# A change to a kernel

A Trainium2 kernel in raw Bass. Each change is traced through the code before it is run; then its result is given, and at the end why.

## The inputs

From the reference program:

~~~python
D_MODEL = 1024
BATCH = 1
SEQ = 512
DEPTH = 2
N_META = 16
ATT_HEAD_DIM = 64
ATT_HEADS = D_MODEL // ATT_HEAD_DIM
ATT_KV_HEADS = ATT_HEADS // 8
ATT_WIDTH = ATT_HEADS * ATT_HEAD_DIM
ATT_KV_WIDTH = ATT_KV_HEADS * ATT_HEAD_DIM
WINDOW = 128
ATT_BLOCK = 128
ROT_DIM = ATT_HEAD_DIM // 4
ROPE_THETA = 500000.0
M_HEADS = 4
M_V_DIM = D_MODEL // M_HEADS
M_QK_DIM = M_V_DIM // 2
M_WIDTH = M_HEADS * M_V_DIM
M_QK_WIDTH = M_HEADS * M_QK_DIM
CHUNK = 64
CONV_K = 4
MIX_WIDTH = ATT_WIDTH + M_WIDTH
SPLIT_SIZES = (ATT_WIDTH, ATT_KV_WIDTH, ATT_KV_WIDTH, ATT_WIDTH,
               M_QK_WIDTH, M_QK_WIDTH, M_WIDTH, M_HEADS, M_HEADS, M_WIDTH, M_WIDTH)
IN_WIDTH = sum(SPLIT_SIZES)
EPS = 1e-6
NEG = -1e30
N_MEM = 256
NEG_INF = -1e30
Q_BLOCK = 128
DIFF_HEADS = 8
DIFF_QK_DIM = 64
DIFF_V_DIM = 2 * DIFF_QK_DIM
DIFF_QK_WIDTH = 2 * DIFF_HEADS * DIFF_QK_DIM
DIFF_WIDTH = DIFF_HEADS * DIFF_V_DIM
DIL_GROUPS = ((128, 1), (512, 4), (2048, 16))
DIL_HEADS = 4
N_BRANCH = 3
def setup_inputs(seed=0):
    out = dict(first_inputs(seed))
    for name, value in second_inputs(seed + 1).items():
        if name != "x":
            out[name + "_2"] = value
    return out
def setup_inputs(seed=0):
    import zlib
    import numpy as np
    out = dict(_drawn_inputs(seed))
    spreads = {}
    factors = {'norm_g': 6.82,
     'attn_q_norm_g': 8.0,
     'attn_k_norm_g': 8.0,
     'attn_sink': 8.0,
     'mlstm_conv_b': 8.0,
     'mlstm_b_i': 177.5,
     'mlstm_out_norm_g': 8.0,
     'g_norm_2': 4.167,
     'diff_lambda_2': 3.033,
     'g_mem_2': 8.0,
     'g_final_2': 22.687}
    for name, (base, spread) in spreads.items():
        noise = np.random.default_rng([zlib.crc32(name.encode()), seed]).standard_normal(out[name].shape)
        drawn = base * np.exp(spread * noise) if base else spread * noise
        out[name] = __import__('jax').numpy.asarray(drawn.astype(out[name].dtype))
    for name, factor in factors.items():
        out[name] = (out[name] * factor).astype(out[name].dtype)
    return out
~~~

## The kernel

This version passes the check below. Parts that the changes do not touch are left out, as marked.

~~~python
from contextlib import ExitStack
import numpy as np
import concourse.bass as bass
from concourse import mybir
F32 = mybir.dt.float32
BF16 = mybir.dt.bfloat16
F32R = mybir.dt.float32r
ALU = mybir.AluOpType
ACT = mybir.ActivationFunctionType
X = mybir.AxisListType.X
L = 528
ZC = 25720
NM = 16
# ... lines 14 to 42 left out
class Ins:
# ... lines 44 to 46 left out
    def then_inc(self, name, *keys, by=1):
        self.eng.newest = (name, self.eng.sig.n.get(name, 0) + by)
        self.eng.sig.mark(name, (self.eng.newest, *keys), by)
        self.eng.open = False
        if self.real is not None:
            self.real.then_inc(self.eng.sig.sem[name], by)
        return self
class Eng:
    def __init__(self, e, name, sig):
        self.e, self.name, self.sig = e, name, sig
        self.seen, self.open, self.newest = {}, False, None
    def wait_ge(self, *keys):
        for k in keys:
            if self.e is None:
                self.sig.asked.add(k)
            elif self.sig.at[k] is not None:
                name, v = self.sig.at[k]
                if v > self.seen.get(name, 0):
                    self.e.wait_ge(self.sig.sem[name], v)
                    self.seen[name] = v
    def bar(self, name):
# ... lines 68 to 75 left out
    def tensor_tensor(self, o, a, b, op):
        return Ins(self, self.e and self.e.tensor_tensor(o, a, b, op))
# ... lines 78 to 96 left out
    def dma_start(self, o, i):
        return Ins(self, self.e and self.e.dma_start(o, i))
def bars(name):
    return [("bar", name, e) for e in ENGINES]
# ... lines 101 to 136 left out
def sched1():
    units = [[("mv", c, a) for a in range(5)] + [("cv", 2 * c, 0), ("cv", 2 * c + 1, 0)] for c in range(4)]
# ... lines 139 to 164 left out
def stream_plan():
# ... lines 166 to 186 left out
        for st in SCHED2:
# ... lines 188 to 219 left out
def fast_piece(r):
    blk, _, what, x, _ = stream_plan()[r]
    return blk == 2 and what == "in" and x >= 10240
# ... lines 223 to 233 left out
    at, owner, before = {}, [], {}
# ... lines 235 to 237 left out
        waits = []
# ... lines 239 to 256 left out
class Order:
    def __init__(self):
        self.o, self.plan = [], stream_plan()
        self.tasks, self.room, self.at = conversions(), 0, 0
        self.taken = self.converted = self.sq = self.g = self.gr = self.tg = self.sw = self.rot = 0
        self.owed = False
    def put(self, *step):
        self.o.append(step)
        if self.owed and step[0].endswith("ev"):
            self.owed = False
            self.weights()
# ... lines 268 to 275 left out
    def halves(self, n):
        self.room += n
        while self.at < len(self.tasks) and halves_of(self.tasks[self.at]) <= self.room:
            t = self.tasks[self.at]
            self.put(*t)
            self.room -= halves_of(t)
            self.at += 1
            self.converted += 1 if t[0] == "w" else 2 * (t[2] == 6)
# ... lines 284 to 298 left out
    def proj(self, key, nid, T, u, h, last=None):
# ... lines 300 to 306 left out
    def projr(self, key, nid, u, h, k0=0, k1=8):
# ... lines 308 to 367 left out
    def block1(self, l, sums):
        put, nid = self.put, l
        put("bar", ("b1", l))
        st = {"conv": None, "turn": []}
# ... lines 372 to 484 left out
        put("bar", ("att", l))
# ... lines 486 to 489 left out
        put("bar", ("pend", l))
        put("ss0", l)
        put("dex", l, 0)
        for h in range(5):
            if h < 4:
                put("mA", l, h)
            if h < 3:
                if h == 2:
                    put("decload", l, 3)
                put("dex", l, h + 1)
            if h >= 2:
                put("hsc", l, h - 2)
# ... lines 502 to 504 left out
            if h >= 1:
# ... lines 506 to 513 left out
                if h == 4:
                    put("hsc", l, 3)
# ... lines 516 to 530 left out
        add, flush = self.squares(1 + l)
        first = [(self.take(1, l, "out", n, 0), self.take(1, l, "out", n, 1)) for n in range(2)]
        for n in range(8):
            p = first[n] if n < 2 else (self.take(1, l, "out", n, 0), self.take(1, l, "out", n, 1))
# ... lines 535 to 538 left out
            if n == 0:
# ... lines 540 to 543 left out
                put("o1", l, 1, first[1], 0, 8)
# ... lines 545 to 551 left out
            if l == 1 and n == 1:
                put("memprep", 0)
# ... lines 554 to 558 left out
            flush()
            self.norm(2, kv)
        return lambda k: flush() if k == 7 else None
    def block2(self, l):
        put, nid = self.put, 2 + l
# ... lines 564 to 570 stand in the diff
                self.proj(("dqk", l, a), nid, 512, self.unit(2, l, 128 * a), 0, True)
                put("dqkev", l, a)
            elif kind == "v":
                if b == 0:
                    st["u"] = self.unit(2, l, 2048 + 256 * a)
                put("dvmm", l, a, b, st["u"])
# ... lines 577 to 579 left out
            else:
                if a % 2 == 0:
                    st["u"] = self.unit(2, l, 3072 + 128 * a)
                self.proj(("dg", l, a), nid, 512, st["u"], a % 2)
                put("dgev", l, a, self.nsq())
        for x in SCHED2[0]:
            work(*x)
# ... lines 587 to 592 stand in the diff
                work(*x)
            if 0 <= s - 2 < 32:
                put("dB", l, s - 2)
            if 0 <= s - 3 < 32:
                put("dC", l, s - 3, self.nsq())
        put("bar", ("dend", l))
        put("dnorm", l)
        for g in range(3):
            for x, col in enumerate((4096, 5632)):
                for c in range(2):
                    u = self.unit(2, l, col + 512 * g + 256 * c)
# ... lines 604 to 609 stand in the diff
                for h in range(8):
                    put("oT", l, h)
                put("yaspill", l)
                put("bar", ("gend", l))
                put("dtload", l)
# ... lines 615 to 622 left out
            else:
# ... lines 624 to 629 left out
                            self.weights()
                    if x < 2:
                        put("lvp", l, g, x + 2)
                for a in range(4):
# ... lines 634 to 644 stand in the diff
            for h in range(2):
                self.proj(("mq", l, 2 * c + h), nid, 512, u, h)
                put("mqev", l, 2 * c + h)
        def lg(c):
            u = self.unit(2, l, 8704 + 256 * c)
            for h in range(2):
                self.proj(("lg", l, 2 * c + h), nid, 512, u, h)
                put("lgev", l, 2 * c + h, self.nsq(), self.ngr())
        put("lse0", l)
        mq(0)
# ... lines 655 to 663 stand in the diff
            for i in range(4):
                put("pn", l, g, i)
        gr = self.gr
        for x in range(17):
# ... lines 668 to 677 left out
        put("bar", ("eend", l))
# ... lines 679 to 686 left out
        def mg(t):
            if t % 2 == 0:
                st["u"] = self.unit(2, l, 9728 + 128 * t)
            self.proj(("mg", l, t), nid, 512, st["u"], t % 2)
            put("mgev", l, t, self.nsq())
        def gates(bi, c, beside=lambda j: None):
            u = self.unit(2, l, 10240 + 1024 * bi + 256 * c)[0]
            tgs[bi, 2 * c], tgs[bi, 2 * c + 1] = tg = self.ntg(), self.ntg()
            n = self.nsq()
            for j in range(7):
                put("fp", l, bi, c, u, j)
                if j:
                    put("fe", l, bi, c, j - 1, n, *tg)
                    self.halves(1)
                beside(j)
            put("fe", l, bi, c, 6, n, *tg)
            self.halves(2)
        put("fA", l, 1)
        mg(0)
        put("fB", l, 0)
        mg(1)
        put("fC", l, 0)
        put("fA", l, 2)
        mg(2)
        put("fB", l, 1)
# ... lines 712 to 721 stand in the diff
            put("yasp", l, k)
        last = l == 1
        if last:
            put("gbload")
        for c in range(4):
            if c:
                gates(0, c)
# ... lines 729 to 736 left out
            gates(1, c)
# ... lines 738 to 740 left out
            gates(2, c)
# ... lines 742 to 751 left out
            for n in (2 * c, 2 * c + 1):
                p = self.take(2, l, "bm", n)
                for bi in (1, 2):
                    put("br", l, n, bi, p)
                    put("brev", l, n, bi, tgs[bi, n])
# ... lines 757 to 762 stand in the diff
            add, flush = self.squares(3)
        first = []
        for n in range(2):
            first.append(self.take(2, l, "out", n))
            put("o2", l, n, first[n], 0, 6)
        for n in range(8):
            p = first[n] if n < 2 else self.take(2, l, "out", n)
# ... lines 770 to 774 left out
            if not last and n == 1:
                put("memprep", l + 1)
# ... lines 777 to 793 left out
        put("final")
def order():
    m = Order()
    m.put("load")
    m.put("lines")
    m.put("consts")
    add, flush = m.squares(0)
# ... lines 801 to 807 left out
    def first(k):
        add(k)
        if k == 7:
            flush()
    sums = m.block1(0, first)
# ... lines 813 to 817 left out
def program(nc, I, out):
    with ExitStack() as ctx:
# ... lines 820 to 825 left out
        with nc.sbuf_tensor("xT", [128, 8 * L], F32) as XT:
            pass
        xT, xTr = k8(XT[:, :]), k8(sb("xTr", 8 * L, F32R)[:, :])
# ... lines 829 to 832 left out
        with nc.sbuf_tensor("aux", [128, 512], F32) as AUX:
# ... lines 834 to 837 left out
        with nc.sbuf_tensor("cst", [128, S_W + 2 * L], F32) as CR:
# ... lines 839 to 850 left out
        stg = [sb(f"st{i}", 1024)[:, :] for i in range(2)]
        cvh = [sb(f"ch{i}", 1024, F32R)[:, :] for i in range(NCV)]
        cvl = [sb(f"cl{i}", 1024, F32R)[:, :] for i in range(NCV)]
        PS = [ctx.enter_context(nc.psum_tensor(f"ps{i}", [128, 2, 512], F32)) for i in range(4)]
        dline = nc.dram_tensor("bias_lines", (20, LINE), F32, kind="Internal").ap()
        x_dram = nc.dram_tensor("x_spill", (2, 128, 4096), F32, kind="Internal").ap()
# ... lines 857 to 859 left out
        halves = [half_piece(r) for r in range(len(stream_plan()))]
        ring_at, ring_before = weight_ring()
        stage_at, stage_prev = stage_ring()
# ... lines 863 to 876 left out
        def first(l, t):
            return NM if l and t < 8 else 0
# ... lines 879 to 908 left out
        def quarters(u):
            p = [staged(u + h).rearrange("p (k n) -> p k n", k=4) for h in range(2)]
            return p[0][:, :, 0:128], p[0][:, :, 128:256], p[1][:, :, 0:128], p[1][:, :, 128:256]
        S1T = CR[:, 2304:2816].rearrange("p (k n) -> p k n", k=4)
        S2T = AUX[:, :].rearrange("p (k n) -> p k n", k=4)
        def source(u, j):
            a11, a21, a12, a22 = quarters(u)
# ... lines 916 to 923 left out
        xs = z(0, 4096).rearrange("p (a d) -> p a d", a=4)
# ... lines 925 to 1036 left out
        def tensor_program(pe):
# ... lines 1038 to 1063 left out
            def sqp(sid, k, n):
# ... lines 1065 to 1068 left out
                pe.wait_ge(("sqa", sid, k) if sid == 0 or k else ("sqs", sid, 6), ("ones",))
# ... lines 1070 to 1072 left out
            def project(key, T, u, h, last, xof, k0=0, k1=8):
# ... lines 1074 to 1078 left out
                for k in range(k0, k1):
                    wh, wl = (x[:, k % 4, c] for x in piece4(u[k // 4]))
                    xh, xl, there = xof(k)
                    pe.wait_ge(("cl", u[k // 4]), there)
# ... lines 1083 to 1094 left out
            def proj_t(key, ring, nid, n, xof, u, last):
                acquire(key, ring)
                ps = ps1(key)
                for k in range(8):
                    wh, wl = (x[:, k % 4, :] for x in piece4(u[k // 4]))
                    pe.wait_ge(("cl", u[k // 4]), ("hl", nid, 7))
# ... lines 1101 to 1112 left out
            def lvpm(l, g, x, c, r):
                wh, wl = piece4(r)
                pe.wait_ge(("cl", r), ("hph", l, g, x), ("hpl", l, g, x))
# ... lines 1116 to 1140 left out
            def qsum(l, t, n):
# ... lines 1142 to 1253 left out
            def mB(l, h, j, n_):
                key, (o, n) = ("mB", l, h, j), TILES[j]
                acquire(key, "BT" if j % 2 else "BO")
                pe.wait_ge(("ps", l, h), ("mv", l, h), ("mvones", l))
# ... lines 1258 to 1262 left out
            def hn(l, k):
                key = ("hn", l, k)
                acquire(key, "P3" if k % 2 else "P2")
                pe.wait_ge(("hsc", l, k // 2))
# ... lines 1267 to 1271 left out
            def o1(l, n, p, k0, k1):
# ... lines 1273 to 1276 left out
                for k in range(k0, k1):
                    wh, wl = (x[:, k % 8, :] for x in piece8(p[k // 8]))
                    _, yh, yl = y_of(k)
                    pe.wait_ge(("cl", p[k // 8]), ("ys", l, k))
# ... lines 1281 to 1298 left out
            def kvk(l, c, p):
# ... lines 1300 to 1302 left out
                pe.wait_ge(("cl", p), ("meml", l))
# ... lines 1304 to 1307 left out
            def kvv(l, a, x, u):
                key, o = ("kvv", l, a, x), slice(128 * a, 128 * a + 128)
                acquire(key, "BA")
                for k in range(8):
                    wh, wl = (y[:, k % 4, :] for y in piece4(u[k // 4]))
                    pe.wait_ge(("cl", u[k // 4]), ("meml", l))
# ... lines 1314 to 1374 left out
            def eT(l, x, q):
                key, (h, g, is_) = ("eT", l, x), DIL_UNITS[x]
                acquire(key, "BT")
                for i, o, c, w, v in dil_blocks(DIL_UNITS[x]):
                    pe.wait_ge(("pn", l, g, i))
# ... lines 1380 to 1401 left out
            def fB(l, i):
# ... lines 1403 to 1418 left out
            def fp(l, bi, c, u, j):
# ... lines 1420 to 1434 left out
                pe.wait_ge(("cl", u, j))
# ... lines 1436 to 1441 left out
            def br(l, n, bi, p):
# ... lines 1443 to 1446 left out
                for k in range(nk):
                    pe.wait_ge(("cl", p), ("bsrc", l, bi, k))
                    m = mm3(ps1(key), vh[:, k0 + k, :], vl[:, k0 + k, :], sh[:, k, :], sl[:, k, :], k == 0, k == nk - 1)
                m.then_inc("pe_branch", ("full", key), *([("wfree", p)] if bi != 1 else []))
            def o2(l, n, p, k0, k1):
# ... lines 1452 to 1455 left out
                for k in range(k0, k1):
                    pe.wait_ge(("cl", p), ("mgs", l, k))
# ... lines 1458 to 1460 left out
            def turn(n):
                key = ("turn", n)
                acquire(key, "BT")
                pe.wait_ge(("o2e", 1, n))
# ... lines 1465 to 1467 left out
            do = dict(xt=xt, sqp=sqp, proj=proj, projr=projr, mvmm=mvmm, dvmm=dvmm, lvmm=lvmm, lvpm=lvpm, lines=lines, qsum=qsum,
# ... lines 1469 to 1480 left out
        def scalar_program(act):
            def w(r):
                act.wait_ge(("st", r), *ring_before[(r,)])
                act.activation(used(r, conv_of(r)[0]), used(r, staged(r)), ACT.Copy).then_inc("act_whi", ("ch", r))
            def cv(u, j):
                act.wait_ge(*ring_before[u, j])
                act.wait_ge(("st", u + (j > 0)) if j in (0, 2, 5) else ("S", u, j))
                act.activation(product(u, j)[0], source(u, j), ACT.Copy).then_inc("act_whi", ("ch", u, j))
            def tph(l, x):
# ... lines 1490 to 1508 left out
            def xt(k):
                if k % 2:
# ... lines 1511 to 1513 left out
                    act.activation(xT[:, k, 0:16], ps[:, 1, 0:16], ACT.Copy).then_inc(
                        "act_xt", ("free", ("xt", k)), ("xT", k))
            def raw(nid, k):
                act.wait_ge(*([("o1e", 0, k), ("psbfree", 0, 3)] if nid else [("xT", k)]))
                act.activation(RH[k], xT[:, k, :], ACT.Identity, scale=P(f"g1_{nid}", k)).then_inc(
                    "act_raw", ("rawh", nid, k))
            def sqa(sid, k, n):
# ... lines 1521 to 1523 left out
                act.wait_ge(("o1e", sid - 1, k) if sid < 3 else ("o2e", 0, k),
                            *(sqw(n) if k < 2 else [("sqs", sid, min(k, 6) - (k < 7))]))
                act.activation(sq[n % 2][:, 0:L - lo], xT[:, k, lo:L], ACT.Square).then_inc("act_sq", ("sqa", sid, k))
# ... lines 1527 to 1571 left out
            def ropeq(l, t, n):
                act.wait_ge(("qr", l, t), ("full", ("qsum", l, t)))
# ... lines 1574 to 1660 left out
            def dex(l, h):
                act.wait_ge(("decm", l, h), ("g_cc", l))
                for i, (a, n) in enumerate(TILES):
                    e = PSB[h % 3][0:n, roff[i] + a:roff[i] + L]
                    act.activation(e, e, ACT.Exp, bias=CC[0:n, i, h:h + 1]).then_inc("act_decay", ("dex", l, h, i))
# ... lines 1666 to 1686 left out
            def memprep(l):
# ... lines 1688 to 1700 left out
            def dqkev(l, t):
# ... lines 1702 to 1813 left out
            def yasp(l, k):
                act.wait_ge(("ya2", l), *(bars(("eend", l)) if k < 5 else [("full", ("fA", l, 3))]))
                act.activation(YAh[:, k, :], YA2[:, k, :], ACT.Copy).then_inc("act_split", ("yah", l, k))
            def fA(l, i):
                key = ("fA", l, i)
                pv = ps2(key).rearrange("p a (b k) -> p (a b) k", b=2)
                act.wait_ge(("fnm", l, i), *bars(("eend", l)))
# ... lines 1821 to 1827 left out
            def fB(l, i):
                key = ("fB", l, i)
                act.wait_ge(("full", key), *bars(("eend", l)))
# ... lines 1831 to 1862 left out
            do = dict(w=w, sqa=sqa, nrm0=nrm0, nrmh=nrmh, prep=prep, lines=lines, qkev=qkev, qkn=qkn, ropeq=ropeq, swap=swap, xt=xt, raw=raw,
                      vtr=vtr, cvev=cvev, conv=conv, mvev=mvev, agev=agev, m_s=m_s, sA=sA, sB=sB, sC=sC, gr=gr,
                      gra=gra, grt=grt, dex=dex, mB=mB, goev=goev, ggev=ggev, ys=ys, memprep=memprep,
                      memturn=memturn, kvvev=kvvev, dqkev=dqkev, dvev=dvev, dgev=dgev, dA=dA, dB=dB, dC=dC,
                      lqev=lqev, lvev=lvev, lvp=lvp, lS=lS, lse0=lse0, mqev=mqev, lse1=lse1, lgev=lgev, eT=eT,
                      eP=eP, yasp=yasp, fA=fA, fB=fB, mgev=mgev, cv=cv, tph=tph, fe=fe, ybs=ybs, yms=yms, mgs=mgs, turn=turn,
                      osq=osq, bar=act.bar)
            for kind, *a in steps:
                if kind in do:
                    do[kind](*a)
        def vector_program(dve):
            def w(r):
                dve.wait_ge(("ch", r))
# ... lines 1876 to 1895 stand in the diff
                dve.scalar_tensor_tensor(x, x, P(f"g2_{l}", k), rstd[:, 0:512], ALU.mult, ALU.mult).then_inc(
                    "dve_fast", ("tn", l, k))
            def tpc(l, c):
                t2, t3, t1, t4 = TX
                o, a, b = ((t1, t3, t1), (t3, t2, t3), (t2, t2, t1), (t4, t4, t2))[c]
                dve.wait_ge(dve.newest)
                dve.tensor_tensor(o, a, b, ALU.subtract).then_inc("dve_fast", ("tp", l, (2, 1, 0, 3)[c]))
            def tpl(l, x):
                dve.wait_ge(("th", l, x))
                dve.tensor_tensor(TL[x], TX[x], TH[x].bitcast(F32), ALU.subtract).then_inc("dve_fast", ("T", l, x))
            def fe(l, bi, c, e, n, ta, tb):
# ... lines 1907 to 1912 left out
                elif e == 3:
                    dve.wait_ge(("full", key, 3))
                    dve.tensor_tensor(U3, r6, p1, ALU.add).then_inc("dve_fast", ("u3", *key))
                elif e == 4:
                    dve.wait_ge(("full", key, 4), ("u3", *key), *tgw(l, tb))
                    dve.tensor_tensor(h[:, 256:512], r5, U3, ALU.add).then_inc("dve_fast", ("c22", *key))
                elif e == 5:
                    dve.wait_ge(("full", key, 5), *tgw(l, tb))
                    dve.tensor_tensor(h[:, 0:256], r6, p1, ALU.add).then_inc("dve_fast", ("free", key, 1), ("c21", *key))
                elif e == 6:
# ... lines 1923 to 1925 left out
            def load():
# ... lines 1927 to 1930 left out
            def xt(k):
# ... lines 1932 to 1935 left out
                dve.tensor_copy(xT[:, k, 16:L], ps[:, 0, :])
                dve.tensor_copy(xT[:, k, 0:16], ps[:, 1, 0:16]).then_inc("dve_xt", ("free", ("xt", k)), ("xT", k))
            def raw(nid, k):
                dve.wait_ge(("rawh", nid, k), *([("full", ("hn", 0, 7)), ("psbfree", 0, 3)] if nid else []))
                dve.scalar_tensor_tensor(RL[nid][k], xT[:, k, :], P(f"g1_{nid}", k), RH[k].bitcast(F32), ALU.mult,
                                         ALU.subtract).then_inc("dve_raw", ("rawl", nid, k))
# ... lines 1942 to 1957 left out
            def nrm(nid, k):
# ... lines 1959 to 1962 left out
                dve.scalar_tensor_tensor(hnf[:, k, 0:T], xT[:, k, L - T:L], g, rstd[:, 0:T], ALU.mult,
                                         ALU.mult).then_inc("dve_ns", ("ns", nid, k))
            def nrml(nid, k):
                if k % 2 == 0:
                    T = L if nid < 2 else 512
                    dve.wait_ge(("hh", nid, k))
                    dve.tensor_tensor(hl[:, k, 0:T], hnf[:, k, 0:T], hh[:, k, 0:T].bitcast(F32), ALU.subtract).then_inc(
                        "dve_hl", ("hl", nid, k))
            def prep():
# ... lines 1972 to 1984 left out
                dve.tensor_tensor(ifl[:, :], ifs, ifh[:, :].bitcast(F32), ALU.subtract).then_inc("dve_prep")
# ... lines 1986 to 1991 left out
                for l in range(2):
                    dve.scalar_tensor_tensor(P("lam", l), stat[:, 5 + 2 * l:6 + 2 * l], -LAM0[l],
                                             stat[:, 4 + 2 * l:5 + 2 * l], ALU.add, ALU.subtract).then_inc(
                        "dve_prep", *([("tk",)] if l else []))
            def qsum(l, t, n):
                key = ("qsum", l, t)
# ... lines 1998 to 2001 left out
            def rope(l, t, n):
# ... lines 2003 to 2008 left out
            def ropeq(l, t, n):
# ... lines 2010 to 2015 left out
                dve.tensor_tensor(QL[t % 3][:, c], q[:, c], QH[t % 3][:, c].bitcast(F32), ALU.subtract).then_inc(
# ... lines 2017 to 2037 left out
            def vtr(l, g):
                k0, kb = ("vtr0", l), ("vtr", l)
                dve.wait_ge(("v0", l))
                dve.tensor_tensor(VS[64:80, :], ps1(k0)[0:16, 0:128], VS[0:16, :].bitcast(F32), ALU.subtract).then_inc(
                    "dve_v", ("free", k0))
                dve.wait_ge(("vh", l))
                dve.tensor_tensor(VL, ps1(kb).rearrange("p (a d) -> p a d", a=4), VH.bitcast(F32),
                                  ALU.subtract).then_inc("dve_v", ("free", kb), ("v", l))
# ... lines 2046 to 2066 left out
            def m_s(l):
# ... lines 2068 to 2079 left out
                dve.tensor_tensor(P0h, P0h, grow(v2(m0), 16), ALU.subtract).then_inc("dve_meta", ("m_a", l))
                dve.tensor_tensor(v2(e0), sk0, v2(m0), ALU.subtract).then_inc("dve_meta", ("m_b", l))
# ... lines 2082 to 2101 left out
            def sA(l, i):
# ... lines 2103 to 2128 left out
                dve.tensor_tensor(XMr[p][:, :, 32:48], Pb[p][:, :, 0:16], XM[p][:, :, 0:16], ALU.subtract).then_inc(
                    "dve_smax", ("sp", l, i))
            def sB(l, i):
                key, c = ("sB", l, i), 256 if i % 4 == 0 else 512
                dve.wait_ge(("sph", l, i))
                dve.tensor_tensor(PTL[i % 2][:, 0:c], ps2(key)[:, 0, 0:c], PTH[i % 2][:, 0:c].bitcast(F32),
                                  ALU.subtract).then_inc("dve_pt", ("free", key), ("spt", l, i))
            def grf(l, x):
                if x == 0:
                    dve.wait_ge(("g_ln", l))
                    dve.scalar_tensor_tensor(lf, ra, 0.0, rb, ALU.min, ALU.subtract).then_inc("dve_gates")
# ... lines 2140 to 2143 left out
                elif x == 1:
                    dve.tensor_tensor_scan(ra, cst[0:4, S_RS:S_RS + L], lf, 0.0, ALU.mult, ALU.add).then_inc("dve_gates")
                    dve.wait_ge(dve.newest)
                    dve.tensor_tensor(rb, li, ra, ALU.subtract).then_inc("dve_gates", ("g_rb", l))
                elif x < 7:
# ... lines 2149 to 2152 left out
                    dve.tensor_tensor(Rall[i], Rall[i], mr[:, a:L], ALU.subtract).then_inc(
# ... lines 2154 to 2162 left out
            def mA(l, h):
                dve.wait_ge(*bars(("pend", l)))
                for x, (i, a, b) in enumerate(MPARTS):
                    key, n = ("mA", l, h, x), TILES[i][1]
                    e = PSB[h % 3][0:n, roff[i] + a:roff[i] + b]
                    dve.wait_ge(("full", key), ("dex", l, h, i))
# ... lines 2169 to 2184 left out
            def hsc(l, h):
# ... lines 2186 to 2190 left out
                m.then_inc("dve_hsc", ("hsc", l, h))
# ... lines 2192 to 2207 left out
            def ys(l, k):
# ... lines 2209 to 2211 left out
                dve.tensor_tensor(lo[:, o:L], y[:, o:L], hi[:, o:L].bitcast(F32), ALU.subtract).then_inc(
                    "dve_split", ("ys", l, k))
            def o1ev(l, n):
# ... lines 2215 to 2217 left out
                dve.tensor_tensor(x, x, tok(key, OUT_T[l]), ALU.add).then_inc("dve_o1", ("free", key), ("o1e", l, n))
            def sqs(sid, k, ns):
                w, (a, b) = L if sid < 2 else 512, (sq[n % 2] for n in ns)
                dve.wait_ge(("sqa", sid, k), ("sqa", sid, 0) if k == 1 else ("sqs", sid, k - 1))
                dve.tensor_tensor(a[:, 0:w], a[:, 0:w], b[:, 0:w], ALU.add).then_inc("dve_sums", ("sqs", sid, k))
            def memprep(l):
# ... lines 2224 to 2227 left out
            def memturn(l):
# ... lines 2229 to 2237 left out
                dve.tensor_tensor(zr(mem_base[l] + 2048, 2048), z(mem_base[l] + 2048, 2048),
                                  zr(mem_base[l], 2048).bitcast(F32), ALU.subtract).then_inc("dve_mem", ("meml", l))
# ... lines 2240 to 2244 left out
            def dqkev(l, t):
                key, j, m_ = ("dqk", l, t), t % 4, t // 4 % 2
                for e in range(2):
                    (r, other), h = own(e), 2 * j + e
                    free = [("free", key)] if e else []
                    if t < 8:
                        dve.wait_ge(("dqh", l, h, m_))
                        dve.scalar_tensor_tensor(rev(QQl[h % 3][m_][r, :]), blocks(tok(key, 512)[r, :]), 0.125,
                                                 rev(QQ[h % 3][m_][r, :].bitcast(F32)), ALU.mult, ALU.subtract).then_inc(
                            "dve_k", *free, ("dql", l, h, m_))
                    else:
                        kk = KK[h % 3][m_]
                        dve.wait_ge(("dkh", l, h, m_))
                        dve.tensor_tensor(kk[other, :], tok(key, 512)[r, :], kk[r, :].bitcast(F32), ALU.subtract).then_inc(
# ... lines 2259 to 2298 left out
            def dnorm(l):
# ... lines 2300 to 2346 left out
            def lse1(l):
# ... lines 2348 to 2357 left out
                dve.tensor_tensor(LS, LS, M1.unsqueeze(1).to_broadcast([4, 3, 512]), ALU.subtract).then_inc(
# ... lines 2359 to 2376 left out
            def pn(l, g, i):
                if g < 2:
# ... lines 2379 to 2381 left out
                    dve.tensor_tensor(ap, ap, grow(fd[:, x0:x0 + 4], wd), ALU.mult).then_inc("dve_pn", ("pn", l, g, i))
# ... lines 2383 to 2413 left out
            def yasp(l, k):
                dve.wait_ge(("yah", l, k))
                dve.tensor_tensor(YAr[:, k, :], YA2[:, k, :], YAh[:, k, :].bitcast(F32), ALU.subtract).then_inc(
                    "dve_split", ("bsrc", l, 0, k))
            def ybs(l, k):
                dve.wait_ge(("ybh", l, k))
                dve.tensor_tensor(YBr[:, k, :], YB[:, k, :], YBh[:, k, :].bitcast(F32), ALU.subtract).then_inc(
                    "dve_split", ("bsrc", l, 1, k))
            def yms(l, k):
                dve.wait_ge(("ymh", l, k))
                dve.tensor_tensor(YMr[:, k, :], YM[:, k, :], YMh[:, k, :].bitcast(F32), ALU.subtract).then_inc(
                    "dve_split", ("bsrc", l, 2, k))
            def mgs(l, n):
                dve.wait_ge(("mgh", l, n))
                dve.tensor_tensor(MGr[:, n, :], MG[:, n, :], MGh[:, n, :].bitcast(F32), ALU.subtract).then_inc(
# ... lines 2429 to 2438 left out
            def fB(l, i):
                key = ("fB", l, i)
                dve.wait_ge(("full", key), *bars(("eend", l)))
# ... lines 2442 to 2445 left out
            def fC(l, i):
                out_ = ("fC", l, i)
                dve.wait_ge(("full", out_), *bars(("eend", l)))
                dve.tensor_copy(YM[:, :, 128 * i:128 * i + 128], ps1(out_).rearrange("p (h t) -> p h t", h=4)).then_inc(
                    "dve_fB", ("free", out_), ("fym", l, i))
            def mgev(l, t, n):
                key = ("mg", l, t)
                dve.wait_ge(("mgt", l, t), *bars(("eend", l)))
# ... lines 2454 to 2459 left out
            def brev(l, n, bi, tg):
                key, s = ("br", l, n, bi), TG[tg % 4]
                dve.wait_ge(("full", key), ("gt", l, bi, n), *bars(("eend", l)))
# ... lines 2463 to 2465 left out
                    return
                dve.scalar_tensor_tensor(s, s, 1.0, tok(key, 512), ALU.add, ALU.mult).then_inc("dve_br", ("free", key))
                dve.wait_ge(dve.newest, ("mg", l, n, bi - 1))
                dve.tensor_tensor(MG[:, n, :], MG[:, n, :], s, ALU.add).then_inc(
                    "dve_br", ("tgfree", tg), ("mg", l, n, bi))
            def o2ev(l, n):
                key = ("o2", l, n)
                dve.wait_ge(("full", key), ("xl", l, n))
                dve.scalar_tensor_tensor(xT[:, n, 16:L], tok(key, 512), 0.5, xT[:, n, 16:L], ALU.mult, ALU.add).then_inc(
                    "dve_o2", ("free", key), ("o2e", l, n))
            def turn(n):
                if n % 2 == 0:
                    key = ("turn", n)
                    dve.wait_ge(("full", key), ("full", ("br", 1, 7, 0)))
                    dve.tensor_copy(OT2[:, :, 128 * n:128 * n + 128], ps1(key).rearrange("p (a t) -> p a t", a=4)).then_inc(
                        "dve_out", ("free", key), ("ot", n))
            def final():
# ... lines 2483 to 2488 left out
            do = dict(w=w, load=load, sqs=sqs, xt=xt, raw=raw, qkev=qkev, vev=vev, gr=gr, nrm=nrm, nrml=nrml, prep=prep, rope=rope, qsum=qsum, ropeq=ropeq, qkn=qkn, swap=swap, vtr=vtr, conv=conv, agev=agev,
                      m_s=m_s, m_t=m_t, m_o=m_o, sA=sA, sB=sB, grf=grf, grt=grt, ss0=ss0, mA=mA, mB=mB, hsc=hsc,
                      ggev=ggev, hn=hn, ys=ys, o1ev=o1ev, memprep=memprep, memturn=memturn, kvk=kvk, dqkev=dqkev,
                      dvev=dvev, dgev=dgev, dA=dA, dA2=dA2, dnorm=dnorm, oT=oT, lqev=lqev, lvev=lvev, lvp=lvp, lS=lS, lse0=lse0,
                      lse1=lse1, lse2=lse2, pn=pn, lgev=lgev, lgm=lgm, eT=eT, eP=eP, yasp=yasp, ybs=ybs, yms=yms,
                      mgs=mgs, fA=fA, fB=fB, fC=fC, mgev=mgev, cv=cv, tpn=tpn, tpc=tpc, tpl=tpl, fe=fe, ymm=ymm, brev=brev, o2ev=o2ev, turn=turn, final=final,
                      bar=dve.bar)
            for kind, *a in steps:
# ... lines 2497 to 2502 stand in the diff
                    pool.tensor_tensor(sq[n % 2], xT[:, k, :], xT[:, k, :], ALU.mult).then_inc("pool_sq", ("sqa", 0, k))
            def nrml(nid, k):
                if k % 2:
                    T = L if nid < 2 else 512
                    pool.wait_ge(("hh", nid, k))
                    pool.tensor_tensor(hl[:, k, 0:T], hnf[:, k, 0:T], hh[:, k, 0:T].bitcast(F32), ALU.subtract).then_inc(
                        "pool_hl", ("hl", nid, k))
            def load():
                pool.memset(rot_all[:, :], 0.0).then_inc("pool_ones", ("rot0",))
            def rope(l, t, n):
                pool.wait_ge(("rotl", n), ("qks", l, t) if t < 8 else ("qkn", l, t))
                c = slice(first(l, t), L)
                pool.tensor_tensor(QF[t % 3][:, c], QF[t % 3][:, c], COS[:, c], ALU.mult).then_inc("pool_rope", ("ropec", l, t))
            def qsum(l, t, n):
# ... lines 2517 to 2521 left out
            def vz(l):
# ... lines 2523 to 2525 left out
            def mvones(l):
                pool.wait_ge(*bars(("b1", l)), ("full", ("q", l, 1)))
                pool.memset(MV[:, :, :, 256:258], 1.0).then_inc("pool_ones", ("mvones", l))
            def pn(l, g, i):
                if g == 2:
                    x0, ap = 16 * g + 4 * i, PD[g][:, i, :, 0:128]
                    pool.wait_ge(("lfw", l))
                    pool.tensor_tensor(ap, ap, grow(fd[:, x0:x0 + 4], 128), ALU.mult).then_inc("pool_pn", ("pn", l, g, i))
# ... lines 2534 to 2537 left out
            def dqkev(l, t):
# ... lines 2539 to 2546 left out
            def dex(l, h):
# ... lines 2548 to 2552 left out
            def hsc(l, h):
                pool.wait_ge(("mss", l, h, 4))
                rsqrt(ssq[:, :, h], 256, ("hss", l, h))
            def memprep(l):
                pool.wait_ge(("ms0", l))
                rsqrt(sm, 1024, ("memr", l))
            def dnorm(l):
                pool.wait_ge(("dss", l, 31))
                rsqrt(ss, 128, ("dsr", l))
# ... lines 2562 to 2568 stand in the diff
        def sync_program(sp):
# ... lines 2570 to 2579 stand in the diff
                sp.dma_start(used(r, staged(r)), used(r, I["stream"][r])).then_inc(
                    f"d_st{stage_at[r]}", ("st", r), by=16)
            def pieces(done):
                while ahead[0] < NP and (stage_prev[ahead[0]] is None or stage_prev[ahead[0]] in done):
                    piece(ahead[0])
                    ahead[0] += 1
            done = set()
            def w(r):
                done.add(r)
                pieces(done)
            def cv(u, j):
                if j == 3:
# ... lines 2592 to 2602 stand in the diff
                    sp.dma_start(xT[:, k, NM:L], x_dram[l][:, 512 * k:512 * k + 512]).then_inc(
                        "d_xl", ("xl", l, k), by=16)
            def load():
                sp.dma_start(onehot, I["c_onehot"]).then_inc("d_lin", by=16)
                sp.dma_start(z(6144 + LINE, 20, 32), I["rel_bias_2"]).then_inc("d_lin", ("lin",), by=16)
                sp.dma_start(cst[:, 0:128], I["c_main"][:, 0:128]).then_inc("d_x", by=16)
                sp.dma_start(meta, I["meta"]).then_inc("d_x", by=16)
                for a in range(4):
                    sp.dma_start(xs[:, a, :], I["x"][0, 128 * a:128 * a + 128, :]).then_inc("d_x", by=16)
                sp.dma_start(par[:, 0:n_given], I["params"]).then_inc("d_x", ("x",), by=16)
            def consts():
                pieces(done)
                sp.dma_start(ifs, I["w_if"]).then_inc("d_consts", by=16)
                sp.dma_start(cst[:, S_BD:S_W], I["c_main"][:, C_BD:C_J]).then_inc("d_consts", by=16)
                sp.dma_start(masks, I["c_main"][:, C_MA:C_W]).then_inc("d_consts", by=16)
                sp.dma_start(lambdas, I["lambdas"]).then_inc("d_consts", ("consts",), by=16)
            def linest():
                sp.wait_ge(("tk",), *[("lsb", c) for c in range(0, LINE, 512)])
                sp.dma_start(dline, lsb).then_inc("d_line", ("line",), by=16)
            def grf(l, x):
                if x == 7:
                    sp.wait_ge(("g_rall", l))
                    for i, (a, n) in enumerate(TILES):
                        sp.dma_start(decay[l][:, roff[i] + a:roff[i] + L], Rall[i]).then_inc(
                            "d_dec", *([("dec", l)] if i == 4 else []), by=16)
            def gr(l):
                sp.wait_ge(("gz", l))
                sp.dma_start(ra, gz[4:8, :]).then_inc("d_gf", ("gf", l), by=16)
            def rot(l, t, n):
                c = slice(first(l, t), L)
                q, r = QF[t % 3][:, c], ROT[n % 2][:, c]
                sp.wait_ge(("qks", l, t) if t < 8 else ("qkn", l, t), ("rot0",) if n < 2 else ("rotfree", n - 2))
                for b in (0, 64):
                    sp.dma_start(r[b:b + 8, :], q[b + 8:b + 16, :]).then_inc(f"d_rot{n % 2}", by=16)
                    sp.dma_start(r[b + 8:b + 16, :], q[b:b + 8, :]).then_inc(
                        f"d_rot{n % 2}", *([("rotl", n)] if b else []), by=16)
            def decload(l, h):
                sp.wait_ge(("dec", l), *(bars(("att", l)) if h < 3 else [("psbfree", l, 0)]))
                src = bass.AP(tensor=decay.tensor, offset=(4 * l + h) * 1808, ap=[[0, 128], [1, 1808]])
                sp.dma_start(PSB[h % 3], src).then_inc(f"d_decl{h % 3}", ("decl", l, h), by=16)
            def memload(l):
                sp.wait_ge(("full", ("br", 0, 7, 0)) if l else ("psbfree", 1, 3))
                sp.dma_start(mem_in[l], I["mem_2"][0].rearrange("(a p) d -> p a d", p=128)).then_inc(
                    "d_mem", ("mem", l), by=16)
            def bias(off, h, nh, wd):
                return bass.AP(tensor=dline.tensor, offset=h * LINE + off, ap=[[1, 128], [LINE, nh], [1, wd]])
            def gload(l, h):
# ... lines 2650 to 2653 left out
                sp.dma_start(GT[h % 3].rearrange("p (a j) -> p a j", a=1), bias(0, h, 1, 896)).then_inc(
                    f"d_gt{h % 3}", ("gload", l, h), by=16)
# ... lines 2656 to 2658 left out
            def yaspill(l):
                sp.wait_ge(("yar", l))
                for x in range(4):
                    sp.dma_start(ya_dram[l][:, 1024 * x:1024 * x + 1024], z(12288 + 1024 * x, 1024)).then_inc(
                        "d_ya", *([("yas", l)] if x == 3 else []), by=16)
            def dtload(l):
                sp.wait_ge(*bars(("gend", l)))
                l2 = DIFF_LINE + DIL_LINES[0]
                sp.dma_start(DT[:, :, 0:256], bias(DIFF_LINE + 1, 8, 4, 256)).then_inc("d_dt", by=16)
                sp.dma_start(DT[:, :, 256:384], bias(l2 + 1, 12, 4, 128)).then_inc("d_dt", by=16)
                sp.dma_start(DT[:, :, 384:512], bias(l2 + DIL_LINES[1] + 1, 16, 4, 128)).then_inc(
                    "d_dt", ("dt", l), by=16)
            def yaload(l):
                sp.wait_ge(("yas", l), *bars(("eend", l)))
                sp.dma_start(z(14336, 4096), ya_dram[l]).then_inc("d_ya", ("ya2", l), by=16)
            def gbload():
                sp.wait_ge(("full", ("fC", 1, 3)))
                sp.dma_start(gb, I["gf_row"]).then_inc("d_gb", ("gb",), by=16)
            def final():
                for a in range(4):
                    sp.wait_ge(("fo", a))
                    sp.dma_start(out[0, 128 * a:128 * a + 128, :], OT2[:, a, :]).then_inc("d_out", ("out", a), by=16)
                sp.wait_ge(("out", 3))
            do = dict(w=w, cv=cv, xsp=xsp, xld=xld, load=load, rot=rot, grf=grf, decload=decload, consts=consts, linest=linest, gr=gr, memload=memload, gload=gload,
                      dA=dA, yaspill=yaspill, dtload=dtload, yaload=yaload, gbload=gbload, final=final)
            for kind, *a in steps:
                if kind in do:
                    do[kind](*a)
        programs = (("tensor", tensor_program), ("vector", vector_program), ("scalar", scalar_program),
                    ("gpsimd", gpsimd_program), ("sync", sync_program))
        names = dict(tensor="pe", vector="dve", scalar="act", gpsimd="pool", sync="sp")
# ... lines 2690 to 2710 left out
def _stream(g):
    plan = stream_plan()
# ... lines 2713 to 2715 left out
        def put(k0, w, r0, c0):
            k, c = w.shape[0] // 128, v.shape[2]
            v[:, k0:k0 + k, :] = w[:, c0:c0 + c].reshape(k, 128, c).transpose(1, 0, 2)
# ... lines 2719 to 2830 left out
~~~

## The check

Each version is built for the chip and then run in the instruction-level simulator with its race detector on. The run must end, and the outputs must be finite and agree with the reference within bounds. A version can fail by a data race, a semaphore race, a deadlock, NaN or inf, wrong values, a read of memory that it has not written, or a refusal by the build. The simulator fills memory that was never written with NaN and refuses most reads of bytes that still belong to an earlier tile.

## Change 1, to the kernel above

~~~diff
--- before.py
+++ after.py
@@ -564,7 +564,6 @@
         put("bar", ("b2", l))
         for h in range(3):
             put("gload", l, h)
-        put("xsp", l)
         st = {}
         def work(kind, a, b):
             if kind == "qk":
@@ -587,6 +586,8 @@
         for s in range(35):
             if s < 32:
                 put("dA", l, s)
+                if s % 4 == 2:
+                    put("xsp", l, s // 4)
             if 0 <= s - 1 < 32:
                 put("dA2", l, s - 1)
             for x in SCHED2[1 + s] if 1 + s < len(SCHED2) else []:
@@ -604,6 +605,14 @@
                     for h in range(2):
                         self.proj(("lq", l, g, x, 2 * c + h), nid, 512, u, h)
                         put("lqev", l, g, x, 2 * c + h)
+                        y = 4 * x + 2 * c + h
+                        if g == 1:
+                            put("tpn", l, y)
+                        elif g == 2 and y < 4:
+                            put("tpc", l, y)
+                        elif g == 2 and y < 6:
+                            put("tph", l, 5 - y)
+                            put("tpl", l, 5 - y)
                         if g and x and c + h == 1:
                             put("lvp", l, g, c)
             if g == 0:
@@ -634,11 +643,6 @@
                     put("lvev", l, g, 0, a, self.alt())
             for i in range(4):
                 put("lS", l, g, i)
-                if g < 2:
-                    put("tpn", l, 4 * g + i)
-                elif i:
-                    put("tpc", l, i - 1)
-        put("tpc", l, 3)
         put("bar", ("send", l))
         def mq(c):
             u = self.unit(2, l, 9216 + 256 * c)
@@ -655,9 +659,6 @@
         put("lse1", l)
         mq(1)
         put("lse2", l)
-        for x in range(2):
-            put("tph", l, x)
-            put("tpl", l, x)
         for g in range(3):
             if g == 1:
                 lg(0)
@@ -712,10 +713,14 @@
         mg(3)
         put("fC", l, 1)
         put("fA", l, 3)
-        for x in (2, 3):
-            put("tph", l, x)
-            put("tpl", l, x)
-        gates(0, 0, lambda j: put("fB", l, 2) if j == 3 else None)
+        def first(j):
+            if j == 3:
+                put("fB", l, 2)
+            elif j in (1, 2):
+                put("tph", l, j + 1)
+                put("tpl", l, j + 1)
+        self.halves(2)
+        gates(0, 0, first)
         put("fC", l, 2)
         put("fB", l, 3)
         for k in range(5, 8):
@@ -757,6 +762,7 @@
                 self.weights()
                 if c == 3:
                     put("xld", l, 2 * n - 10, 2 * n - 8)
+        self.room -= 2
         for n in (6, 7):
             put("mgs", l, n)
         if not last:
@@ -1876,20 +1882,9 @@
                 hi, lo = (used(r, x) for x in conv_of(r))
                 dve.tensor_tensor(lo, used(r, staged(r)), hi.bitcast(F32), ALU.subtract).then_inc("dve_wlo", ("cl", r))
             def cv(u, j):
-                a11, a21, a12, a22 = quarters(u)
-                if j == 0:
-                    dve.wait_ge(("st", u), ("st", u + 1), *bars(("eend", stream_plan()[u][1])))
-                    dve.tensor_tensor(S1T, a21, a22, ALU.add).then_inc("dve_wsum", ("S", u, 4))
-                    dve.wait_ge(dve.newest)
-                    dve.tensor_tensor(S2T, S1T, a11, ALU.subtract).then_inc("dve_wsum", ("S", u, 1))
-                elif j == 1:
-                    dve.tensor_tensor(a21, a11, a21, ALU.subtract).then_inc("dve_wsum", ("S", u, 3))
                 hi, lo = product(u, j)
                 dve.wait_ge(("ch", u, j), *([("S", u, j)] if j in (1, 3, 4, 6) else []))
                 dve.tensor_tensor(lo, source(u, j), hi.bitcast(F32), ALU.subtract).then_inc("dve_wlo", ("cl", u, j))
-                if j == 2:
-                    dve.wait_ge(("S", u, 1))
-                    dve.tensor_tensor(a12, a12, S2T, ALU.subtract).then_inc("dve_wsum", ("S", u, 6))
             def tpn(l, k):
                 x = xT[:, k, NM:L]
                 dve.wait_ge(("xs", l), ("rstd", 2 + l))
@@ -2497,6 +2492,20 @@
                 if kind in do:
                     do[kind](*a)
         def gpsimd_program(pool):
+            units = [r for r in range(len(stream_plan())) if fast_piece(r) and stream_plan()[r][4] == 0]
+            older = dict(zip(units, [None] + units))
+            def cv(u, j):
+                a11, a21, a12, a22 = quarters(u)
+                if j == 0:
+                    pool.wait_ge(("st", u), ("st", u + 1), *bars(("eend", stream_plan()[u][1])))
+                    pool.tensor_tensor(a21, a11, a21, ALU.subtract).then_inc("pool_wsum", ("S", u, 3))
+                    pool.wait_ge(pool.newest, *([("cl", older[u], 1)] if older[u] is not None else []))
+                    pool.tensor_tensor(S2T, a22, a21, ALU.subtract).then_inc("pool_wsum", ("S", u, 1))
+                    pool.wait_ge(pool.newest, *([("cl", older[u], 4)] if older[u] is not None else []))
+                    pool.tensor_tensor(S1T, S2T, a11, ALU.add).then_inc("pool_wsum", ("S", u, 4))
+                elif j == 2:
+                    pool.wait_ge(("cl", u, 2))
+                    pool.tensor_tensor(a12, a12, S2T, ALU.subtract).then_inc("pool_wsum", ("S", u, 6))
             def sqa(sid, k, n):
                 if sid == 0:
                     pool.wait_ge(("xT", k), *sqw(n))
@@ -2562,7 +2571,7 @@
             def final():
                 pool.wait_ge(("so",))
                 rsqrt(so[:, 8:12], 1024, ("so2",))
-            do = dict(sqa=sqa, dqkev=dqkev, dex=dex, hsc=hsc, memprep=memprep, dnorm=dnorm, final=final, nrml=nrml, load=load, rope=rope, qsum=qsum, vz=vz, mvones=mvones, pn=pn, bar=pool.bar)
+            do = dict(sqa=sqa, dqkev=dqkev, dex=dex, hsc=hsc, memprep=memprep, dnorm=dnorm, final=final, nrml=nrml, load=load, rope=rope, qsum=qsum, vz=vz, mvones=mvones, pn=pn, cv=cv, bar=pool.bar)
             for kind, *a in steps:
                 if kind in do:
                     do[kind](*a)
@@ -2570,10 +2579,15 @@
             NP = len(stream_plan())
             free_of, ahead = {}, [0]
             for r in range(NP):
-                free_of[r] = ("cl", r) if not fast_piece(r) else ("cl", r, 3) if stream_plan()[r][4] == 0 else ("cl", r - 1, 6)
+                if not fast_piece(r):
+                    free_of[r] = [("cl", r)]
+                elif stream_plan()[r][4] == 0:
+                    free_of[r] = [("S", r, 4), ("cl", r, 3)]
+                else:
+                    free_of[r] = [("cl", r - 1, 6)]
             def piece(r):
                 if stage_prev[r] is not None:
-                    sp.wait_ge(free_of[stage_prev[r]])
+                    sp.wait_ge(*free_of[stage_prev[r]])
                 if stage_at[r] == 2:
                     l = stream_plan()[r][1]
                     sp.wait_ge(("ybr", l, 3), *bars(("eend", l)))
@@ -2592,11 +2606,10 @@
                     w(u)
                 elif j == 6:
                     w(u + 1)
-            def xsp(l):
-                sp.wait_ge(*[("o2e", 0, n) if l else ("o1e", 1, n) for n in range(8)])
-                for k in range(8):
-                    sp.dma_start(x_dram[l][:, 512 * k:512 * k + 512], xT[:, k, NM:L]).then_inc(
-                        "d_xs", *([("xs", l)] if k == 7 else []), by=16)
+            def xsp(l, k):
+                sp.wait_ge(("o2e", 0, k) if l else ("o1e", 1, k))
+                sp.dma_start(x_dram[l][:, 512 * k:512 * k + 512], xT[:, k, NM:L]).then_inc(
+                    "d_xs", *([("xs", l)] if k == 7 else []), by=16)
             def xld(l, k0, k1):
                 sp.wait_ge(("xs", l), ("full", ("fs", l, 2, 3), 6))
                 for k in range(k0, k1):
~~~

### Trace

1. The diff, hunk by hunk.
   - (a) `put("xsp", l)` goes. `put("xsp", l, s // 4)` comes at `s % 4 == 2`: DRAM `x_dram`, semaphore `d_xs`.
   - (b) `tpn`, `tpc`, `tph`/`tpl` 1 and 0 move into the `lq` loops of g = 1 and g = 2: xT, `TX`, `TH`, `TL`.
   - (c) The old `tpn`/`tpc` puts around `lS` and the old `tph` 0, 1 after `lse2` go.
   - (d) `tph`/`tpl` 2 and 3 move inside the first `gates`, with `halves(2)` before it. `self.room -= 2` follows the c loop.
   - (e) The VectorE `cv` loses the sums S1T, S2T, a21, a12. A GpSimd `cv` makes them, on semaphore `pool_wsum`.
   - (f) `free_of` becomes lists, and the first half gains `("S", r, 4)`.
   - (g) `xsp(l, k)` spills one block.

2. Spill. In `range(35)` under `s < 32`, `s % 4 == 2` gives s = 2, 6, …, 30, so k = 0 … 7, each once. Each waits for `("o2e", 0, k)` or `("o1e", 1, k)`, the last writer of that block. `("xs", l)` is marked at k = 7, so its value counts all eight increments of 16: 128 for l = 0 and 256 for l = 1. Could an intermediate value release a reader? The Trainium skill's DMA page says only the full count shows landed data. The waits printed here (`tpn`, `xld`) use the full count, and no smaller value of `d_xs` is waited on. The l = 1 spills come after `o2e` of layer 0, which waits for `("xl", 0, n)`, itself behind `xs` 0. The counts do not mix.

3. `tpn`. With `enumerate((4096, 5632))`, two c and two h, y = 4x + 2c + h runs 0 … 7. At g = 1 all eight k are scaled in place. The wait `("xs", l), ("rstd", 2 + l)` stands; `xs` is issued in the earlier `dA` loop, ahead of this position on the sync queue. The last old position was after `lS` of g = 1, so the last read of `rstd` is no later than before.

4. `tpc`. At g = 2, y = 0 … 3 issues t1 = t3−t1, t3 = t2−t3, t2 = t2−t1, t4 = t4−t2, marking T 2, 1, 0, 3. Is `dve.wait_ge(dve.newest)` enough with evacuations in between? The newest VectorE increment belongs to an instruction after the last `tpn` or `tpc`, and VectorE is a strict FIFO, as the Trainium skill's TensorE page states. Completion of the newest therefore covers the earlier ones. The old sequence put `lS` between the two in the same manner.

5. `tph`. At y = 4 it is index 1, whose `("tp", l, 1)` was issued at y = 1; at y = 5 it is index 0, issued at y = 2. `tpl` waits for `th`. The written regions `TH[0]`, `TH[1]`, `TL[0]`, `TL[1]` now start before the `("send", l)` bar instead of after it. Does something still live there? The addresses and the body of `tph` are left out. A `send` wait inside it would now hang ACT, and a buffer used by `lS` would race; neither is shown. This remains open.

6. `tph` 2 and 3. `gates` calls `beside(j)` after `fp` j and `fe` j−1, so T2 is queued before `fp` 3 and T3 before `fp` 4. Which products need them? The sums pair S2 with j = 1, S3 with j = 3, S1 with j = 4 and a22 with j = 5. With Winograd's T2, T3, T1, T4 under keys 0, 1, 2, 3, j = 4 needs index 2 and j = 5 needs index 3. Both are queued in time. The name `first` is later rebound to a list, after `gates` has returned from using it.

7. `halves(2)`. Conversions run two halves ahead until `room -= 2`, so net room is zero. Could ACT stop on a ring slot freed by a product that needs a later ACT step? Taking the tightest ring, the two early conversions wait for `fp` 0 and 1, which need no T 2 or 3. A later one that waits for `fp` 2 or `fp` 3 needs at most T index 1, already made; one that waits for `fp` 4 has `tph` 2 queued ahead, and one that waits for `fp` 5 has `tph` 3 ahead. At the unit's end `fe` 6 precedes its `halves(2)`. The ring waits themselves and `NCV` are left out, so the margin cannot be fully counted, but the printed order has no cycle.

8. GpSimd sums, arithmetic. New a21 = a11 − a21 is S3. S2T = a22 − S3 = a21 + a22 − a11. S1T = S2T + a11 = a21 + a22. The old values are the same up to rounding, and a12 − S2T is unchanged. Operands are fp32 SBUF views, `[128, 4, 128]`, legal for GpSimd; no PSUM is touched.

9. Hazards of those sums.
   - a21 and a11 are covered by `("st", u)`, a22 by `("st", u + 1)`.
   - S2T is overwritten after `cl` of the older unit's j = 1, which waited for `ch`, so both readers are done. The older S6 read on GpSimd precedes in the same semaphore, and the wait on `pool.newest` covers it.
   - S1T is overwritten after `cl` j = 4.
   - Inside the unit each dependent op waits on `pool.newest`, which meets the warning of the Trainium skill's GPSIMD page about consecutive Pool instructions.
   - a12 is overwritten after `cl` j = 2, which follows ACT's read; S2T was waited for before the S1T op.
   - The first unit has `None` and waits for the `eend` bars. `older` chains layer 1 to the last unit of layer 0.

10. Removed VectorE waits. `cv` dropped `st` and the `eend` bars. For j = 0, 2, 5 `ch` stands behind ACT's own wait for `st`; for the others `S` is waited for directly. Later users of AUX or CR behind VectorE still follow `cl` 6, which waits for S 6, the last GpSimd access.

11. Staging. The first half holds a11 and a21: its last readers are the S1T op (`S` 4) and j = 3 (`cl` 3), both listed. The second half holds a12 and a22: `cl` 6 follows S 6, and S 6 follows the S2T read. `done` is added at j = 3 and j = 6, after the producing steps in order. GpSimd's waits on `cl` of older units point backwards, so no cycle arises. `cv=cv` is registered.

12. Weighing. Spill, sums, staging and product order close on printed lines. The riskiest accesses are the writes of `TH`/`TL` 0 and 1 before `send`, whose addresses are unseen; next is the conversion lead. The new `cv` itself is closed by `("st", u)`, `("st", u + 1)`, the `eend` bars, `("cl", older[u], 1)`, `("cl", older[u], 4)`, `("cl", u, 2)` and `pool.newest`. No failure is shown, so a pass is forecast, with a data race as the main alternative.

Verdict before the run: it passes the check (chance of passing: 68 in 100).

### Result

The version failed with a semaphore race.

~~~text
SemaphoreRace: DVE (I-24187) waits for semaphore $248 d_xl >= 16, which can be met by SP (I-32051) (incremented it to 16) and also by SP (I-32064) (incremented it to 128): on hardware the wait may pass after either.
~~~

## Trying a fix

VectorE waits for `d_xl` >= 16 in `o2ev(0, 0)`: `("xl", 0, 0)` counts only the first load, I-32051. `xld` issues eight DMAs, reaching 128 at I-32064. Its waits, `xs` and the last product, precede all of them; none puts I-32064 after VectorE's wait or after I-32051's completion. Issue order on sync does not order completions. The moved conversions (`self.halves(2)`, `self.room -= 2`) and new `free_of` waits likely removed an indirect order; the exact one rests on left-out lines. A repair needs a wait that counts every load in flight. One `xld` call per layer issues all eight, so no load can stand behind `o2ev`; each `xl` key then means the full count. Eight semaphores would also do, but $248 leaves little room. Other printed shared DMA counts are awaited in full.

~~~diff
--- before.py
+++ after.py
@@ -2611,9 +2611,13 @@
                 sp.dma_start(x_dram[l][:, 512 * k:512 * k + 512], xT[:, k, NM:L]).then_inc(
                     "d_xs", *([("xs", l)] if k == 7 else []), by=16)
+            loaded = set()
             def xld(l, k0, k1):
+                if l in loaded:
+                    return
+                loaded.add(l)
                 sp.wait_ge(("xs", l), ("full", ("fs", l, 2, 3), 6))
-                for k in range(k0, k1):
+                for k in range(8):
                     sp.dma_start(xT[:, k, NM:L], x_dram[l][:, 512 * k:512 * k + 512]).then_inc(
-                        "d_xl", ("xl", l, k), by=16)
+                        "d_xl", *([("xl", l, n) for n in range(8)] if k == 7 else []), by=16)
             def load():
                 sp.dma_start(onehot, I["c_onehot"]).then_inc("d_lin", by=16)
~~~

`o2ev` of layer 0 now waits for 128 and of layer 1 for 256, so each wait counts all loads issued. Layer 1's loads stay behind `xs` 1, whose spills wait for every `o2e` of layer 0. A printed `xld` call precedes the `o2` loop, so no deadlock is expected. The last blocks are written earlier; the same product wait guards them, but a left-out reader could have relied on a later sync wait. Another fault may also have been hidden. Chance of passing: 77 in 100.

The patched version passed the check.

The run confirms that the loads of a layer issued together, with one full count for every `xl` wait, pass the check; it was not run on a chip. The patch cures the fault but orders more than needed: `o2ev` of block 0 now waits for all eight loads, and the interleaving of `xld` with the stream is given up. That the moved conversions or the new `free_of` waits removed an order is a guess at left-out lines. The sentence that a repair needs a wait that counts every load in flight is too strict: a load whose increments are ordered after the wait, or after the increments that it counts, may stay uncounted. That no left-out reader of the last blocks relied on their later load rests on the passing check alone.

## Why change 1 failed

The deciding rule is that, unless an earlier wait already shows the awaited count to the waiting engine, an increment of another DMA that a wait does not count is safe only when ordered after the wait, or after the increments that it counted; with no wait between them, issue order alone does not order the increments of DMAs spread over engines. Here the increment of I-32064 is ordered after neither. The lines of `xld` and `o2ev` also stand in the passing kernel, and the printed lines do not show a wait that protects them there. Which order kept the check quiet is not shown, and no run isolates it. The failing version could also go wrong on a chip: the increments of one DMA come from up to 16 engines that finish independently, so a count of 16 can be made up of increments of several loads while part of block 0 has not landed.

The trace in hindsight. Step 2 used the wait of `o2ev` on `("xl", 0, n)` only to order the spills. It asked the right question of `d_xs`, whether an intermediate value could release a reader, and did not put it to `d_xl`, whose lines the change does not edit. There `("full", key), ("xl", l, n)` beside `"d_xl", ("xl", l, k), by=16` answers it the other way. Steps 10 and 12 followed the work that left VectorE but did not ask which standing waits on that engine it retimes. The sentence of step 12 that no failure is shown does not hold, since the printed lines of `xld` and `o2ev` show this intermediate wait.

The doubt of step 5 on `TH` and `TL` 0 and 1 before `send` concerns lines that the patched version keeps, and that version passed.

To carry over. When a change moves work off an engine or retimes DMAs, check the untouched waits too: a wait for an intermediate count of a semaphore that several DMAs share is unsafe unless an earlier wait already shows that count to the waiting engine, or every increment that it does not count is ordered after the wait or after the increments that it counts. An earlier pass of the same lines does not show that order.
